# A change to a kernel

A Trainium2 kernel in raw Bass. Each change is traced through the code before it is run; then its result is given, and at the end why.

## The inputs

From the reference program:

~~~python
D_MODEL = 2048
BATCH = 1
SEQ = 256
DEPTH = 2
N_EVEN = (DEPTH + 1) // 2
N_ODD = DEPTH // 2
A_HEAD_DIM = 64
A_HEADS = D_MODEL // 128
A_KV_HEADS = A_HEADS // 8
A_WIDTH = A_HEADS * A_HEAD_DIM
A_KV_WIDTH = A_KV_HEADS * A_HEAD_DIM
WINDOW = 128
A_BLOCK = 128
ROPE_THETA = 10000.0
B_HEAD_DIM = 128
B_HEADS = (D_MODEL // 2) // B_HEAD_DIM
B_WIDTH = B_HEADS * B_HEAD_DIM
B_CHUNK = 16
LB_FLOOR = 1e-30
C_HEAD_DIM = 128
C_HEADS = D_MODEL // C_HEAD_DIM
C_WIDTH = C_HEADS * C_HEAD_DIM
C_BLOCK = 128
EVEN_SPLITS = [A_WIDTH, A_KV_WIDTH, A_KV_WIDTH, A_WIDTH, B_WIDTH, B_WIDTH, B_WIDTH, B_WIDTH]
EVEN_IN = sum(EVEN_SPLITS)
EVEN_MIX = A_WIDTH + B_WIDTH
ODD_IN = 4 * C_WIDTH
EPS = 1e-6
HEAD_DIM = 128
N_HEADS = D_MODEL // HEAD_DIM
BRANCH_WIDTH = N_HEADS * HEAD_DIM
DSWA_PATTERNS = ((128, 1), (512, 4), (2048, 16))
N_GROUPS = 3
DSWA_QBLOCK = 128
MOBA_BLOCK = 256
MOBA_TOPK = 3
MOBA_QCHUNK = 16
N_MIXERS = 2
N_A = (DEPTH + 1) // 2
N_B = DEPTH // 2
NEG = -1e30
def setup_inputs(seed=0):
    out = dict(first_inputs(seed))
    for name, value in second_inputs(seed + 1).items():
        if name != "x":
            out[name + "_2"] = value
    return out
def setup_inputs(seed=0):
    import zlib
    import numpy as np
    out = dict(_drawn_inputs(seed))
    spreads = {}
    factors = {'ln_even': 4.323,
     'q_norm_a': 8.0,
     'k_norm_a': 8.0,
     'sinks_a': 8.0,
     'g_norm_b': 6.285,
     'ln_odd': 5.235,
     'norm_w_2': 8.0,
     'mod_b_2': 5.685,
     'final_norm_w_2': 2.843}
    for name, (base, spread) in spreads.items():
        noise = np.random.default_rng([zlib.crc32(name.encode()), seed]).standard_normal(out[name].shape)
        drawn = base * np.exp(spread * noise) if base else spread * noise
        out[name] = __import__('jax').numpy.asarray(drawn.astype(out[name].dtype))
    for name, factor in factors.items():
        out[name] = (out[name] * factor).astype(out[name].dtype)
    return out
~~~

## The kernel

This version passes the check below. Parts that the changes do not touch are left out, as marked.

~~~python
from contextlib import ExitStack
from dataclasses import dataclass, field
import numpy as np
import concourse.bass as bass
from concourse import mybir
F32 = mybir.dt.float32
F32R = mybir.dt.float32r
U32 = mybir.dt.uint32
ALU = mybir.AluOpType
ACT = mybir.ActivationFunctionType
AXIS_X = mybir.AxisListType.X
P = 128
SEQ = 256
TILES = SEQ // P
D = 2048
KT = D // P
CHUNK = 512
UNIT_K = 2
UNIT = UNIT_K * CHUNK
PAIRS = KT // UNIT_K
H_RING = PAIRS + 1
HPC = CHUNK // P
EPS = 1e-6
LAYERS = 4
A_DIM, A_HEADS, A_KV = 64, 16, 2
B_HEADS = 8
HEADS = 16
LB_FLOOR = 1e-30
LN_SHIFT = 50
NEG = -1e30
RAW_N, SPLIT_N, SLOT_N = 5, 4, 12
AHEAD = 3
HEAD_PAIRS = 2
FIRST = 1024
FOLD = 32
WIDE_K, WIDE = 2 * UNIT_K, CHUNK // 2
QUAD = 4
MOVES = QUAD * QUAD
TURN = UNIT // QUAD
AQ, AK, AV, AG = 0, 1024, 1152, 1280
BQ, BF, BI, BG = 2304, 3328, 4352, 5376
C_IDENT, C_ONES, C_EPS, C_FIXED = 0, P, 2 * P, 2 * P + 1
E_LEVEL, E_WINDOW, E_COS, E_SIN, E_TABLES = 0, 7 * P, 9 * P, 9 * P + 64, 10 * P
E_QK_NORM, E_G_NORM, E_ALL = 10 * P, 11 * P, 12 * P
M_STICK, M_TRI, M_ODD = 0, 3 * P, 4 * P
M_DIL, M_MOBA, M_SECOND = 0, 8 * P, 10 * P
MASK_W = max(M_ODD, M_SECOND)
LEVELS = [1, 2, 4, 8, 16, 32, 64]
FAR = 1e30
SLOPES = [float(np.exp2(np.float32(-8.0) * np.float32(i) / np.float32(HEADS))) for i in range(1, HEADS + 1)]
V_LN_EVEN, V_NORM, V_C, V_LB, V_LN_ODD = 0, KT, 3 * KT, 4 * KT, 4 * KT + B_HEADS
V_ROWS = 5 * KT + B_HEADS
EXP_LN = "natural_log_exp_and_others"
# ... lines 54 to 69 left out
        same = (p // (2 * s)) == (c // (2 * s))
# ... lines 71 to 90 left out
    def __init__(self, engine):
        self.engine, self.seen = engine, {}
    def wait_ge(self, sem, n):
        if n > self.seen.get(sem.name, 0):
            self.seen[sem.name] = n
            self.engine.wait_ge(sem, n)
class Steps:
    def __init__(self, sem):
        self.sem, self.n = sem, 0
    def one(self):
        self.n += 1
        return 1
class Tables:
    def __init__(self, act):
        self.act, self.held = act, None
    def exp_ln(self):
        if self.held != EXP_LN:
            self.act.preload_act_table_set(EXP_LN)
            self.held = EXP_LN
    def other(self):
        self.held = None
def up(a, s):
    return a.rearrange("p (b two s) -> p b two s", two=2, s=s)[:, :, 1, :]
def down(a, s):
    return a.rearrange("p (b two s) -> p b two s", two=2, s=s)[:, :, 0, :]
def columns(c):
    return slice(c * CHUNK, (c + 1) * CHUNK)
@dataclass
class Chunk:
# ... lines 120 to 127 left out
    slot: int = -1
    func: object = ACT.Copy
    scale: float = 1.0
    col: int = 0
    last: int = -1
    out_n: int = 0
    psum_sem: object = None
    psum_n: int = 0
    gate_n: int = 0
    feature_n: int = 0
    tail: bool = False
    unit_k: int = UNIT_K
    wide_n: int = 0
    turn_n: int = 0
    scaled: bool = False
    plain: bool = False
    part: int = 0
    after_av: int = 0
    after_pv: int = 0
    after_gate: int = 0
    after_fold: int = 0
    after_rot: int = 0
    after_hgrn: int = 0
@dataclass
class Unit:
    n: int
    chunk: Chunk
    pair: int
    k0: int
    first: bool
    last: bool
    fine: int = 0
@dataclass
class Item:
# ... lines 162 to 178 left out
    h_free: int = 0
    ready: int = 0
    fine: int = 0
    dve_n: int = 0
# ... lines 183 to 187 left out
ORDER = ["rows", "squares", "split", "mod_start", "mod", "unit", "evac", "turn", "resid", "sum", "row", "gate", "mod_fold", "mod_cols",
# ... lines 189 to 191 left out
    def __init__(self):
        self.units = []
        self.chunks = []
        self.slots = {}
        self.slot_of = {}
        self.ready = {}
        self.fetches = []
    def at(self, slot, kind, **fields):
        item = fields.pop("item", None) or Item(**fields)
        self.slots.setdefault(slot, []).append((kind, item))
        return item
    def chunk(self, layer, phase, w, col0, form, to, **fields):
        c = Chunk(len(self.chunks), layer, phase, w, col0, form, to, **fields)
        self.chunks.append(c)
        return c
    def run(self, chunk, pairs=range(PAIRS)):
        for i, pair in enumerate(pairs):
            self.units.append(Unit(len(self.units), chunk, pair, pair * UNIT_K, i == 0, i == PAIRS - 1))
        chunk.last = len(self.units) - 1
    def wide(self, layer, phase, w, col0, **fields):
        return [self.chunk(layer, phase, w, col0 + part * WIDE, "wide", "slot", width=WIDE, unit_k=WIDE_K, part=part, **fields)
                for part in range(2)]
    def run_wide(self, chunks):
        for c in chunks:
            for i in range(KT // WIDE_K):
                self.units.append(Unit(len(self.units), c, 2 * i + 1, i * WIDE_K, i == 0, i == KT // WIDE_K - 1))
            c.last = len(self.units) - 1
# ... lines 219 to 236 left out
def out_projection(plan, layer, w, order):
    cs = []
    for c in range(D // CHUNK):
        ch = plan.chunk(layer, 2 * layer + 1, w, c * CHUNK, "token", "resid", col=c * CHUNK)
        plan.run(ch, order)
        cs.append(ch)
    return cs
def window_items(plan, group, start, step):
    for n in range(16):
        s = int(start + n * step)
        it = plan.at(s, "qk", layer=0, group=group, head=group * 8 + n // 2, tile=n % 2, banks=(0,), t_banks=(1,), o_bank=2)
        plan.at(s + 1, "ex", item=it)
        plan.at(s + 2, "tr", item=it)
        plan.at(s + 3, "pv", item=it)
    return s + 3
def hgrn_items(plan, group, start, step):
    for stage, after in enumerate((0, 1, 3, 4, 6)):
        plan.at(start + after, "hg_soft", group=group, stage=stage)
    for stage, after in ((0, 2), (2, 4), (3, 7)):
# ... lines 256 to 258 left out
        at = int(s + 1 + n * step)
# ... lines 260 to 268 left out
        it = plan.at(h, "ho", group=group, tile=tile, banks=(3,))
# ... lines 270 to 272 left out
def soft_items(plan, layer, group, start, step):
    for n in range(HPC * TILES):
        s = int(start + n * step)
        split = layer == 2
        it = plan.at(s, "qk", layer=layer, group=group, head=group * HPC + n // 2, tile=n % 2,
                     banks=(n % 2,), t_banks=(2,) if split else (2 + n % 2,), o_bank=3 if split else 2 + n % 2)
        plan.at(s + 1, "ex", item=it)
        plan.at(s + 2, "tr", item=it)
        plan.at(s + (4 if split else 3), "pv", item=it)
    return s + (4 if split else 3)
def stick_items(plan, group, start, step):
    for n in range(HPC):
        s = int(start + n * step)
        it = plan.at(s, "z", layer=1, group=group, head=group * HPC + n, banks=(n % 2,), t_banks=(2,), o_bank=3)
        plan.at(s + 1, "zp", item=it)
        plan.at(s + 3, "rc", item=it)
        plan.at(s + 4, "wm", item=it)
        plan.at(s + 6, "av", item=it)
    return s + 6
def gates(plan, chunks, done):
    slots = [max(ch.last, after) + 1 for ch, after in zip(chunks, done)]
    order = sorted(range(len(chunks)), key=lambda i: slots[i])
    for n, i in enumerate(order):
        chunks[i].gate_n = 4 * chunks[i].layer + n + 1
        plan.at(slots[i], "gate", layer=chunks[i].layer, chunk=chunks[i])
    return slots
# ... lines 299 to 304 left out
        free = h["last"][m - H_RING] + 1 if m >= H_RING else 0
        slot = boundary + 0.1 + 0.2 * p if p < HEAD_PAIRS else first + p - HEAD_PAIRS
        if layer == 1:
            slot = max(free, first - PAIRS + 2) if p < PAIRS - 2 else first + p - PAIRS + 3
        it = plan.at(slot, "hin", layer=layer, pair=p, n=m, banks=(m % 4,), h_free=free)
# ... lines 310 to 317 left out
    ready = {}
# ... lines 319 to 321 left out
    before = 0
    for p in out_order:
        m = len(h["last"])
        free = h["last"][m - H_RING] + 1 if m >= H_RING else 0
        slot = max(ready[p][0] + 2, free, before + 1)
        before = slot
# ... lines 328 to 333 left out
    layer, third = divmod(j, 3)
    plan.at(lo - 3, "mod_start", third=j, ready=lo - 3)
    for i in range(2 * KT):
        slot = lo + (hi - lo) * i // (2 * KT)
# ... lines 338 to 345 left out
def make_plan(t, s):
    plan = Plan()
# ... lines 348 to 351 left out
    outs = out_projection(plan, 0, t["w_out_even"][0], order)
    plan.ready.update({"kv": kv, "f": f, "q": q, "i": i, "aq": aq})
    it = plan.at(kv.last + 1, "rot", group=2, stage=0)
    plan.at(kv.last + 2, "rot_norm", item=it)
# ... lines 356 to 358 left out
    it = plan.at(kv.last + 7, "keysT", banks=(0,))
    plan.at(kv.last + 8, "kT_copy", item=it)
    e, done = 0, []
# ... lines 362 to 367 left out
        it = plan.at(r, "rot", group=g, stage=0)
# ... lines 369 to 373 left out
            plan.at(max(r + 7, e + 1) + part + 1, "qT_copy", item=it)
        e = window_items(plan, g, max(r + 10, e + 4), (1.5, 2)[g])
        done.append(e)
    gated = gates(plan, zs, done)
    for g in range(2):
        zs[2 + g].after_gate = zs[g].gate_n
    ends.append(outs[-1].last)
    halves(plan, 0, zs, gated, order, -1, h)
    w = t["w_in_odd"][0]
    qkv, zs = [], []
    for g in range(4):
        a = 3 * (g % 2)
        c0 = g * CHUNK
        free = max(0, (g - 1) * HPC)
        q = plan.chunk(1, 2, w, c0, "turn", "slot", slot=a, scaled=True, after_av=free)
        k = plan.chunk(1, 2, w, D + c0, "turn", "slot", slot=a + 1, plain=True, after_av=free)
        v = plan.chunk(1, 2, w, 2 * D + c0, "token", "slot", slot=a + 2, after_av=free)
        for c in (q, k, v):
            plan.run(c)
        qkv.append((q, k, v))
    for g in range(4):
        zs.append(plan.chunk(1, 2, w, 3 * D + g * CHUNK, "token", "slot", slot=6 + g % 2, func=ACT.Silu, col=g * CHUNK,
                             after_gate=4 + g - 1 if g > 1 else 0))
        plan.run(zs[-1])
    outs = out_projection(plan, 1, t["w_out_odd"][0], range(PAIRS))
    done = [stick_items(plan, g, qkv[g][1].last + 7, 5) for g in range(4)]
    plan.slot_of.update({(1, g, key): c.slot for g in range(4) for key, c in zip("qkv", qkv[g])})
    plan.ready.update({(1, g): qkv[g] for g in range(4)})
    gated = gates(plan, zs, done)
    halves(plan, 1, zs, gated, range(PAIRS), ends[-1], h)
    ends.append(outs[-1].last)
    plan.at(outs[0].last, "masks")
    w = t["a_w_in_2"][0]
    qkv, zs, j = [], [], 0
    for g in range(4):
        qkv.append([])
        for k in (2, 0, 1, 3, 4, 5, 6, 7, 8):
            free = HPC * TILES * ((j - 11) // 9 + 1) if j >= 11 else 0
            place = dict(slot=j % 11, after_pv=32 + free if free else 0)
            c = plan.chunk(2, 4, w, k * D + g * CHUNK, "token" if k % 3 == 2 else "turn", "slot", plain=k % 3 == 0, **place)
            plan.run(c)
            plan.slot_of[2, g, "qkv"[k % 3], k // 3] = c.slot
            qkv[-1].append(c)
            j += 1
    for g in range(4):
        zs.append(plan.chunk(2, 4, w, 9 * D + g * CHUNK, "token", "slot", slot=11, func=ACT.Silu, col=g * CHUNK,
                             after_gate=8 + g if g else 0, after_fold=0 if g else 8))
        plan.run(zs[-1])
    outs = out_projection(plan, 2, t["a_w_out_2"][0], range(PAIRS))
    plan.ready.update({(2, g): (qkv[g][-2], qkv[g][-1]) for g in range(4)})
    done = [soft_items(plan, 2, g, qkv[g][-1].last + 2, 2) for g in range(4)]
    gated = gates(plan, zs, done)
    halves(plan, 2, zs, gated, range(PAIRS), ends[-1], h)
    ends.append(outs[-1].last)
    w = t["b_w_in_2"][0]
    qkv, zs = [], []
    for g in range(4):
        a = 3 * (g % 2)
        c0 = g * CHUNK
        free = 64 + (g - 1) * HPC * TILES if g > 1 else 0
        q = plan.chunk(3, 6, w, c0, "turn", "slot", slot=a, plain=True, after_pv=free)
        k = plan.chunk(3, 6, w, D + c0, "turn", "slot", slot=a + 1, after_pv=free)
        v = plan.chunk(3, 6, w, 2 * D + c0, "token", "slot", slot=a + 2, after_pv=free)
        for c in (q, k, v):
            plan.run(c)
        qkv.append((q, k, v))
        for key, c in zip("qkv", qkv[-1]):
            plan.slot_of[3, g, key, 0] = c.slot
    for g in range(4):
        zs.append(plan.chunk(3, 6, w, 3 * D + g * CHUNK, "token", "slot", slot=6 + g % 2, func=ACT.Silu, col=g * CHUNK,
                             after_gate=12 + g - 1 if g > 1 else 0))
        plan.run(zs[-1])
    outs = out_projection(plan, 3, t["b_w_out_2"][0], range(PAIRS))
    plan.ready.update({(3, g): (qkv[g][1], qkv[g][2]) for g in range(4)})
    done = [soft_items(plan, 3, g, qkv[g][2].last + 2, 2) for g in range(4)]
    gated = gates(plan, zs, done)
# ... lines 450 to 458 left out
    for c in plan.chunks:
        if c.to == "slot":
            plan.at(c.last + 1, "evac", chunk=c)
            if c.form == "turn":
                plan.at(c.last + 1, "turn", chunk=c)
        else:
            c.tail = c.last in ends[1:]
# ... lines 466 to 481 left out
        slot = u.n - AHEAD
        if slot < 0:
            slot = -1 + 0.2 * u.n
        elif slot in ends[1:]:
# ... lines 486 to 491 left out
    plan.chunks.sort(key=lambda c: c.last)
# ... lines 493 to 513 left out
                c.psum_sem, c.psum_n = (s.evac_done if b.to == "slot" else s.x_done), b.out_n
    held = {}
    count = {}
    def use(it, kind, banks, sem, n):
        it.before[kind] = [held[b] for b in banks if b in held]
        for b in banks:
            held[b] = Use(sem, n)
    order = sorted(plan.slots)
    walk = []
    for slot in order:
        walk += sorted(plan.slots[slot], key=lambda w: ORDER.index(w[0]))
    plan.walk = walk
    for kind, it in walk:
# ... lines 527 to 586 left out
    plan.h_index = h["index"]
    ring = [None] * RAW_N
    for kind, it in walk:
# ... lines 590 to 596 left out
    plan.raw = {}
    for j, (u, it, _) in enumerate(plan.fetches):
        key = ("unit", u.n) if u else ("mod", it.n)
        plan.raw[key] = (j % RAW_N, j // RAW_N + 1)
class Memory:
    def __init__(self, nc, ctx):
        def sb(name, shape, dt=F32):
            return ctx.enter_context(nc.sbuf_tensor(name, shape, dt))
# ... lines 605 to 610 left out
        self.slots = [sb(f"slot{i}", [P, TILES * CHUNK]) for i in range(SLOT_N)]
# ... lines 612 to 631 left out
        self.proj = [ctx.enter_context(nc.psum_tensor(f"proj{i}", [P, 2 * CHUNK], F32)) for i in range(2)]
        self.att = ctx.enter_context(nc.psum_tensor("att", [P, 4 * CHUNK], F32))
# ... lines 634 to 645 left out
    def bank(self, b, lo=0, hi=CHUNK):
        return self.att[:, b * CHUNK + lo:b * CHUNK + hi]
    def halves(self, place):
        return self.h[:, place, :, 0, :], self.h[:, place, :, 1, :]
    def in_tiles(self, a):
        return a.rearrange("p (k a n) -> p k a n", k=UNIT_K, a=TILES)
    def in_order(self, h, layer):
        if layer == 2:
            return h.rearrange("p k (n a) -> p k a n", a=TILES)
        return h.rearrange("p k (a n) -> p k a n", a=TILES)
    def col(self, row):
        return self.vec[:, row:row + 1]
    def rstd(self, tile):
        return self.row_rstd[:, 1, tile:tile + 1]
    def query_rstd(self, tile):
        return self.row_rstd[:, 2, tile:tile + 1]
    def lb(self, i):
        return self.lb_vec[:, i * B_HEADS:(i + 1) * B_HEADS]
    def half(self, c):
        return self.feature(c.slot)[:, 2 * c.part:2 * c.part + 2, :]
    def val(self, it):
        return self.slots[4][:, it.n % 2 * CHUNK:(it.n % 2 + 1) * CHUNK].rearrange("p (k n) -> p k n", k=UNIT_K)
    def token(self, i):
        return self.slots[i][:, :].rearrange("p (a n) -> p a n", a=TILES)
    def feature(self, i):
        return self.slots[i][:, :].rearrange("p (h n) -> p h n", h=HPC)
    def stationary(self, i, h, tile):
        return self.slots[i][:, :].rearrange("p (t h n) -> p t h n", t=TILES, h=HPC)[:, tile, h, :]
    def moving(self, i, h):
        return self.slots[i][:, :].rearrange("p (a t h j) -> p t h a j", a=QUAD, t=TILES, h=HPC)[:, :, h, :, :]
    def turn_into(self, c, a):
        if c.plain:
            return self.slots[c.slot][:, :].rearrange("p (b a j) -> p b a j", a=QUAD, j=FOLD)[:, :, a, :]
        return self.slots[c.slot][:, a * TURN:(a + 1) * TURN].rearrange("p (b j) -> p b j", j=FOLD)
    def keys(self):
        return self.slots[2][:, :].rearrange("p (g v n) -> p g v n", g=A_KV, v=2)
    def head_rstd(self, group):
        lo, n = ((0, 16), (16, 16), (0, 4))[group]
        return self.head_sums[:, :, lo:lo + n]
    def prob(self, it):
        if it.layer == 0:
            r = (it.n % 4) * 256
            total = (it.tile + 1) * P
            return self.mod_acc[:, r:r + total], self.mod_acc[:, 1024 + r:1024 + r + total]
        depth, total = (3, 4 * P) if it.layer == 2 else (4, (it.tile + 1) * P)
        r = (it.n % depth) * (1536 // depth)
        return self.work_a[:, r:r + total], self.work_b[:, r:r + total]
    def stick(self, it):
        r = (it.n % 2) * 768
        return (self.work_a[:, r:r + 384], self.work_a[:, r + 384:r + 768],
                self.work_b[:, r:r + 384], self.work_b[:, r + 384:r + 768])
    def stat(self, it):
        return [self.stats[:, it.n % 4, j:j + 1] for j in range(5)]
    def hgrn(self):
        return [self.slots[6 + j] for j in range(6)]
class Signals:
    def __init__(self, nc, ctx):
        def sem(name):
            return ctx.enter_context(nc.semaphore(name))
# ... lines 705 to 720 left out
        self.diag_ready = sem("diag_ready")
        self.row_mm = sem("row_mm")
        self.row_ready = sem("row_ready")
        self.xn_dve = sem("xn_dve")
        self.xn_act = sem("xn_act")
        self.h_mm_first = sem("h_mm_first")
        self.h_hi_first = sem("h_hi_first")
        self.h_first = sem("h_first")
        self.val_first = sem("val_first")
        self.val_ready = sem("val_ready")
        self.sums_clear = sem("sums_clear")
        self.tail_done = sem("tail_done")
        self.x_tail = sem("x_tail")
        self.evac_feature = sem("evac_feature")
        self.stage_full = sem("stage_full")
        self.turn_landed = sem("turn_landed")
        self.query_scale = sem("query_scale")
        self.wide_half = sem("wide_half")
        self.hi_ready = sem("hi_ready")
        self.lo_dve = sem("lo_dve")
        self.h_mm = sem("h_mm")
        self.h_hi = sem("h_hi")
        self.h_done = sem("h_done")
        self.evac_done = sem("evac_done")
        self.x_done = sem("x_done")
        self.gated = sem("gated")
        self.mod_done = sem("mod_done")
        self.mod_folded = sem("mod_folded")
        self.mod_mm = sem("mod_mm")
        self.mod_vec_ready = sem("mod_vec_ready")
        self.gate_part = sem("gate_part")
# ... lines 752 to 759 left out
        self.rden_ready = sem("rden_ready")
        self.z_done = sem("z_done")
        self.z_soft = sem("z_soft")
        self.logsig = sem("logsig")
# ... lines 764 to 812 left out
        self.pool_step = sem("pool_step")
# ... lines 814 to 831 left out
def tensor_unit(pe, w, m, s, plan, u):
# ... lines 833 to 852 left out
    if c.form == "wide":
        xs = [m.h[:, plan.h_index[c.phase, u.pair - 1 + kk // UNIT_K] % H_RING, kk % UNIT_K, :, :] for kk in range(WIDE_K)]
        blocks = [(slice(b * P, (b + 1) * P), b * CHUNK) for b in range(WIDE // P)]
        for kk, x in enumerate(xs):
            for ws, at in blocks:
                pe.matmul(ps[:, at:at + CHUNK], hi[:, kk, ws], x.rearrange("p two n -> p (two n)"),
                          start=u.first and kk == 0, stop=False)
        w.wait_ge(s.lo_dve, u.n + 1)
        for kk, x in enumerate(xs):
            for ws, at in blocks:
                done = pe.matmul(ps[:, at:at + SEQ], lo[:, kk, ws], x[:, 0, :], start=False,
                                 stop=u.last and kk == WIDE_K - 1)
        done.then_inc(s.unit_done, 1)
        return
    for kk in range(c.unit_k):
        if u.fine and kk == 1:
            w.wait_ge(s.h_done, plan.h_index[c.phase, u.pair] + 1)
        start, stop = u.first and kk == 0, u.last and kk == c.unit_k - 1
        if c.form in ("token", "turn"):
            pair = u.pair - (c.unit_k - 1 - kk) // UNIT_K
            x_hi, x_lo = (h[:, kk % UNIT_K, :] for h in m.halves(plan.h_index[c.phase, pair] % H_RING))
            for tile in range(TILES):
                o = ps[:, tile * CHUNK:tile * CHUNK + c.width]
                xs = slice(tile * P, (tile + 1) * P)
                pe.matmul(o, x_hi[:, xs], hi[:, kk, :], start=start, stop=False)
                pe.matmul(o, x_hi[:, xs], lo[:, kk, :], start=False, stop=False)
                done = pe.matmul(o, x_lo[:, xs], hi[:, kk, :], start=False, stop=stop)
        else:
            for b in range(HPC):
                o = ps[:, b * SEQ:(b + 1) * SEQ]
                ws = slice(b * P, (b + 1) * P)
                pe.matmul(o, hi[:, kk, ws], x_hi[:, kk, :], start=start and b % 2 == 0, stop=False)
                pe.matmul(o, hi[:, kk, ws], x_lo[:, kk, :], start=False, stop=False)
                done = pe.matmul(o, lo[:, kk, ws], x_hi[:, kk, :], start=False, stop=stop and b % 2 == 1)
    done.then_inc(s.unit_done, 1)
def tensor_qk(pe, w, m, s, plan, it):
    keys = (it.tile + 1) * P
    if it.layer == 0:
        w.wait_ge(s.keys_t, 1)
        w.wait_ge(s.query_t, 2 * (it.group + 1))
        w.wait_ge(s.small_landed, 80)
        q = m.feature(5)[:, it.head % 8 // 2, it.tile * P:(it.tile + 1) * P]
        k = m.keys()[:, it.group, it.head % 2, 0:keys]
        pe.matmul(m.bank(it.banks[0], 0, keys), q, k, start=True, stop=True).then_inc(s.qk_done, 1)
        return
    w.wait_ge(s.turn_landed, 16 * MOVES * plan.ready[it.layer, it.group][0].turn_n)
    h = it.head % HPC
    own = slice(it.tile, it.tile + 1)
    blocks = [(0, slice(0, it.tile + 1), 0)]
    if it.layer == 2:
        blocks = [(0, slice(0, TILES), 0), (1, own, SEQ), (2, own, SEQ + P)]
    for g, tiles, at in blocks:
        q = m.stationary(plan.slot_of[it.layer, it.group, "q", g], h, it.tile)
        k = m.moving(plan.slot_of[it.layer, it.group, "k", g], h)[:, tiles, :, :]
        o = m.bank(it.banks[0], at, at + (tiles.stop - tiles.start) * P)
        done = pe.matmul(o.rearrange("p (t a j) -> p t a j", a=QUAD, j=FOLD), q, k, start=True, stop=True)
    done.then_inc(s.qk_done, 1)
def tensor_pv(pe, w, m, s, plan, it):
    prob_t = m.prob(it)[1]
    w.wait_ge(s.prob_t, it.n + 1)
    o = m.bank(it.o_bank, 0, P) if it.layer == 0 else m.bank(it.o_bank, 256, 256 + P)
    blocks = [(0, 0), (0, 1), (1, it.tile), (2, it.tile)] if it.layer == 2 else [(0, kt) for kt in range(it.tile + 1)]
    if it.layer:
        w.wait_ge(s.evac_done, plan.ready[it.layer, it.group][1].out_n)
    for b, (g, kt) in enumerate(blocks):
        if it.layer == 0:
            v = m.token(0)[:, kt, A_KV * A_DIM:2 * A_KV * A_DIM]
        else:
            h = it.head % HPC
            v = m.token(plan.slot_of[it.layer, it.group, "v", g])[:, kt, h * P:(h + 1) * P]
        done = pe.matmul(o, prob_t[:, b * P:(b + 1) * P], v, start=b == 0, stop=b == len(blocks) - 1)
    done.then_inc(s.pv_done, 1)
def tensor_stick(pe, w, m, s, plan, kind, it):
    h = it.head % HPC
    n = it.n
    soft, plus, logsig, weights = m.stick(it)
    q = m.moving(plan.slot_of[1, it.group, "q"], h)
    k = [m.stationary(plan.slot_of[1, it.group, "k"], h, tile) for tile in range(TILES)]
    v = m.token(plan.slot_of[1, it.group, "v"])[:, :, h * P:(h + 1) * P]
    if kind == "z":
        w.wait_ge(s.turn_landed, 16 * MOVES * plan.ready[1, it.group][1].turn_n)
        z = m.bank(it.banks[0], 0, 3 * P).rearrange("p (t a j) -> p t a j", a=QUAD, j=FOLD)
        pe.matmul(z[:, 0:2, :, :], k[0], q, start=True, stop=True)
        pe.matmul(z[:, 2, :, :], k[1], q[:, 1, :, :], start=True, stop=True).then_inc(s.z_done, 1)
    elif kind == "rc":
        w.wait_ge(s.plus_ready, n + 1)
        w.wait_ge(s.masks_landed, 16)
        rc = m.bank(it.t_banks[0], 0, 3 * P)
        pe.matmul(rc[:, 2 * P:3 * P], m.tri, plus[:, 2 * P:3 * P], start=True, stop=True)
        pe.matmul(rc[:, 0:2 * P], m.tri, plus[:, 0:2 * P], start=True, stop=False)
        pe.matmul(rc[:, P:2 * P], m.ones, plus[:, 2 * P:3 * P], start=False, stop=True).then_inc(s.rc_done, 1)
    else:
        w.wait_ge(s.w_ready, n + 1)
        w.wait_ge(s.evac_done, plan.ready[1, it.group][2].out_n)
        o = m.bank(it.o_bank, 0, 2 * P)
        pe.matmul(o[:, 0:P], weights[:, 0:P], v[:, 0, :], start=True, stop=True)
        pe.matmul(o[:, P:2 * P], weights[:, P:2 * P], v[:, 0, :], start=True, stop=False)
        pe.matmul(o[:, P:2 * P], weights[:, 2 * P:3 * P], v[:, 1, :], start=False, stop=True).then_inc(s.av_done, 1)
def tensor_hgrn(pe, w, m, s, plan, kind, it):
    F, Q, I, T, K, S = m.hgrn()
    work = [m.work_a, m.work_b][it.stage % 2]
    if kind == "hg_mm":
# ... lines 955 to 957 left out
        else:
            w.wait_ge(s.hg_kin, it.group + 1)
            w.wait_ge(s.evac_done, plan.ready["q"][it.group].out_n)
        for h in range(HPC):
            cols = slice(h * SEQ + it.tile * P, h * SEQ + (it.tile + 1) * P)
            if it.stage < len(LEVELS):
                size = LEVELS[it.stage]
                later = m.bank(it.banks[0], h * P // 2, (h + 1) * P // 2).rearrange("p (b s) -> p b s", s=size)
                done = pe.matmul(later, work[:, cols], up(work[:, cols], size), start=True, stop=True)
            else:
                done = pe.matmul(m.bank(it.banks[0], h * P, (h + 1) * P), K[:, cols], Q[:, cols], start=True, stop=True)
        done.then_inc(s.hg_mm, 1)
    elif kind == "hg_cross":
        w.wait_ge(s.hg_q, 8 * it.group + 8)
        w.wait_ge(s.hg_k, 8 * it.group + 8)
        for h in range(HPC):
            done = pe.matmul(m.bank(3, h * P, (h + 1) * P), m.work_b[:, h * SEQ:h * SEQ + P],
                             m.work_b[:, h * SEQ + P:(h + 1) * SEQ], start=True, stop=True)
        done.then_inc(s.cross_mm, 1)
    else:
        w.wait_ge(s.selected, 16 * (it.group + 1))
        w.wait_ge(s.cross_ready, it.group + 1)
        w.wait_ge(s.evac_done, plan.ready["i"][it.group].out_n)
        cross = m.work_b[:, 1024:1536]
        v = m.token(8)
        for h in range(HPC):
            hs = slice(h * P, (h + 1) * P)
            own = T[:, it.tile * CHUNK + h * P:it.tile * CHUNK + (h + 1) * P]
            done = pe.matmul(m.bank(3, h * P, (h + 1) * P), own, v[:, it.tile, hs], start=True, stop=it.tile == 0)
            if it.tile == 1:
                done = pe.matmul(m.bank(3, h * P, (h + 1) * P), cross[:, hs], v[:, 0, hs], start=False, stop=True)
        done.then_inc(s.ho_mm, 1)
MOD_MM = (1, 2, 6, 7, 8, 12)
def tensor_program(pe, m, s, plan):
    w = Once(pe)
    for kind, it in plan.walk:
# ... lines 994 to 1030 left out
        elif kind == "hout":
            w.wait_ge(s.gated, it.ready)
            for j in range(UNIT_K):
                k = it.pair * UNIT_K + j
# ... lines 1035 to 1070 left out
        elif kind == "mod_cols":
            w.wait_ge(s.mod_folded, 2 * it.n)
            pe.matmul(m.bank(3, 0, D // FOLD), m.fold_ones, m.mod_fold, start=True, stop=True).then_inc(s.mod_mm, 1)
        elif kind == "mod_gate":
            w.wait_ge(s.mod_done, 2 * KT * (it.third + 1))
            pe.matmul(m.bank(it.banks[0]), m.ones, m.mod_acc[:, columns(it.part)], start=True, stop=True).then_inc(s.mod_mm, 1)
def scalar_hgrn(act, w, m, s, plan, kind, it, own, tables):
    if kind in ("hg_soft", "hg_exp"):
        tables.exp_ln()
    F, Q, I, T, K, S = m.hgrn()
# ... lines 1081 to 1121 left out
def scalar_program(act, m, s, plan, t, out):
    w = Once(act)
    tables = Tables(act)
    own = Steps(s.act_step)
    act.dma_start(m.ln_rows[0:KT, :], t["ln_even"].rearrange("l (k p) -> (l k) p", p=P)).then_inc(s.ln_landed, 16)
    at = 0
# ... lines 1128 to 1131 left out
    for kind, it in plan.walk:
# ... lines 1133 to 1139 left out
        elif kind == "evac" and (it.chunk.out_n or it.chunk.wide_n):
            c = it.chunk
            w.wait_ge(s.unit_done, c.last + 1)
            w.wait_ge(s.av_done, c.after_av)
            w.wait_ge(s.pv_done, c.after_pv)
            w.wait_ge(s.gated, c.after_gate)
            w.wait_ge(s.mod_folded, c.after_fold)
# ... lines 1147 to 1213 left out
        elif kind == "hin":
# ... lines 1215 to 1217 left out
            if it.fine:
                rest = 1
                w.wait_ge(s.val_first, it.layer - 1)
                act.activation(hi[:, 0, :], val[:, 0, :], ACT.Copy).then_inc(s.h_hi_first, 1)
            w.wait_ge(s.val_ready, it.ready)
            act.activation(hi[:, rest:, :], val[:, rest:, :], ACT.Copy).then_inc(s.h_hi, 1)
        elif kind == "hout":
# ... lines 1225 to 1250 left out
        elif kind == "z":
            tables.exp_ln()
            soft = m.stick(it)[0]
            w.wait_ge(s.z_done, it.n + 1)
            w.wait_ge(s.logsig, it.n - 1)
            act.activation(soft, m.bank(it.banks[0], 0, 3 * P), ACT.Abs).then_inc(s.act_step, own.one())
# ... lines 1257 to 1299 left out
def ring_free(it):
    first, depth = {0: (0, 4), 2: (32, 3), 3: (64, 4)}[it.layer]
    return max(it.n - depth + 1, first)
# ... lines 1303 to 1373 left out
    src = m.token(0 if keys else 3)
# ... lines 1375 to 1428 left out
def vector_hgrn(dve, w, m, s, plan, kind, it, own):
    F, Q, I, T, K, S = m.hgrn()
    g = it.group
    heads = [(slice(h * SEQ, (h + 1) * SEQ), g * HPC + h) for h in range(HPC)]
    if kind == "hg_soft" and it.stage == 0:
        w.wait_ge(s.evac_feature, plan.ready["f"][g].feature_n)
        w.wait_ge(s.hg_done, g)
        dve.scalar_tensor_tensor(out=T[:, :], in0=F[:, :], scalar=-1.0, in1=F[:, :], op0=ALU.mult,
# ... lines 1437 to 1475 left out
    elif kind == "hg_mm":
# ... lines 1477 to 1488 left out
        else:
            mask = m.ident.bitcast(U32).unsqueeze(1).to_broadcast([P, HPC, P])
            dst = half.rearrange("p (h n) -> p h n", h=HPC)
            src = m.bank(it.banks[0]).rearrange("p (h n) -> p h n", h=HPC)
        dve.copy_predicated(dst, mask, src).then_inc(s.selected, 1)
    elif kind == "ho_sum":
        n = 2 * g + it.tile + 1
# ... lines 1496 to 1498 left out
    elif kind == "ho_scale":
        n = 2 * g + it.tile + 1
        c0 = A_HEADS * A_DIM + g * CHUNK
        w.wait_ge(s.ho_rstd, n)
        w.wait_ge(s.small_landed, 80)
        for h in range(HPC):
            at = it.tile * HPC + h
            o = Q[:, at * P:(at + 1) * P]
            last = dve.scalar_tensor_tensor(out=m.mixed[:, it.tile, c0 + h * P:c0 + (h + 1) * P], in0=o,
                                            scalar=m.hgrn_sums[:, 1, at:at + 1], in1=m.g_norm, op0=ALU.mult, op1=ALU.mult)
        if it.tile == TILES - 1:
# ... lines 1510 to 1512 left out
def vector_program(dve, m, s, plan):
    w = Once(dve)
    own = Steps(s.dve_step)
    squares_at = 0
    for kind, it in plan.walk:
# ... lines 1518 to 1523 left out
            dve.tensor_tensor(m.w_lo[ring][:, 0:size], m.raw[i][:, 0:size], m.w_hi[ring][:, 0:size].bitcast(F32),
                              ALU.subtract).then_inc(s.lo_dve, 1)
        elif kind == "rows":
            w.wait_ge(s.rows_mm, 1)
            dve.tensor_copy(m.vec[:, 0:KT], m.bank(3, 0, KT)).then_inc(s.vec_ready, 1)
        elif kind == "rows2":
            w.wait_ge(s.rows_mm, 2)
            dve.tensor_copy(m.vec[:, KT:V_ROWS], m.bank(3, 0, V_ROWS - KT)).then_inc(s.vec_ready, 1)
        elif kind == "evac" and it.chunk.turn_n:
            c = it.chunk
            src = m.proj[c.n % 2]
            if c.layer < 2:
                src = m.slots[c.slot]
                w.wait_ge(s.evac_done, c.out_n)
            w.wait_ge(s.unit_done, c.last + 1)
            w.wait_ge(s.turn_landed, 16 * MOVES * (c.turn_n - 1))
            blocks = "p (b g j) -> p b g j"
            dve.transpose(m.stage[:, :].rearrange("p (g b j) -> p b g j", g=QUAD, j=FOLD),
                          src[:, :].rearrange(blocks, g=QUAD, j=FOLD)).then_inc(s.stage_full, 1)
        elif kind == "evac" and it.chunk.feature_n:
            c = it.chunk
            w.wait_ge(s.unit_done, c.last + 1)
            w.wait_ge(s.row_ready, min(c.layer, 1) + 1)
            w.wait_ge(s.av_done, c.after_av)
            w.wait_ge(s.pv_done, c.after_pv)
            w.wait_ge(s.hg_done, c.after_hgrn)
            if c.form == "wide":
                sums = m.proj[c.n % 2][:, :].rearrange("p (b two n) -> p b two n", two=2, n=SEQ)
                w.wait_ge(s.wide_half, c.wide_n)
                done = dve.tensor_tensor(m.half(c), sums[:, :, 0, :], m.half(c), ALU.add)
                if c.layer < 2:
# ... lines 1555 to 1559 left out
                continue
            src = m.proj[c.n % 2][:, :].rearrange("p (h n) -> p h n", h=HPC)
            row = m.rstd_row.unsqueeze(1).to_broadcast([P, HPC, SEQ])
            dve.tensor_tensor(m.feature(c.slot), src, row, ALU.mult).then_inc(s.evac_feature, 1)
        elif kind == "squares" or kind == "resid":
            if kind == "squares":
                w.wait_ge(s.x_landed[it.n], 16)
            else:
                c = it.chunk
                xs = m.x_res[:, :, columns(it.n)]
                src = m.proj[c.n % 2][:, :].rearrange("p (a n) -> p a n", a=TILES)
                w.wait_ge(s.unit_done, c.last + 1 if not c.tail else 0)
                if c.tail:
                    for tile in range(TILES):
                        if tile == 0:
                            w.wait_ge(s.tail_done, it.layer)
                        else:
                            w.wait_ge(s.unit_done, c.last + 1)
                        part = src[:, tile, :]
                        if it.layer >= 2:
                            part = m.token(2)[:, tile, :]
                            w.wait_ge(s.gate_part, 4 * (it.layer - 1))
                            dve.tensor_tensor(part, src[:, tile, :], m.gate_row[:, columns(it.n)],
                                              ALU.mult).then_inc(s.dve_step, own.one())
                            w.wait_ge(s.dve_step, own.n)
# ... lines 1585 to 1590 left out
                elif it.layer < 2:
                    dve.tensor_tensor(xs, xs, src, ALU.add).then_inc(s.x_done, 1)
                else:
                    gate = m.gate_row[:, columns(it.n)].unsqueeze(1).to_broadcast([P, TILES, CHUNK])
                    w.wait_ge(s.gate_part, 4 * (it.layer - 1))
                    dve.tensor_tensor(m.token(2), src, gate, ALU.mult).then_inc(s.dve_step, own.one())
                    w.wait_ge(s.dve_step, own.n)
                    dve.tensor_tensor(xs, xs, m.token(2), ALU.add).then_inc(s.x_done, 1)
                w.wait_ge(s.x_done, c.out_n)
            lo, into = 0, it.n
# ... lines 1601 to 1627 left out
        elif kind == "hin":
# ... lines 1629 to 1645 left out
            else:
# ... lines 1647 to 1668 left out
                w.wait_ge(s.h_hi, it.n + 1)
                w.wait_ge(s.val_ready, it.ready)
                dve.tensor_tensor(lo[:, rest:, :], val[:, rest:, :], hi[:, rest:, :].bitcast(F32), ALU.subtract).then_inc(s.h_done, 1)
        elif kind == "hout":
# ... lines 1673 to 1686 left out
        elif kind == "mod_fold":
            if it.n == 1:
# ... lines 1689 to 1692 left out
                ones = m.mod_fold[:, 0:FOLD].unsqueeze(1).to_broadcast([P, P // FOLD, FOLD])
                dve.tensor_copy(m.fold_ones.rearrange("p (q f) -> p q f", f=FOLD), ones).then_inc(s.dve_step, own.one())
                w.wait_ge(s.dve_step, own.n)
            turned = m.slots[11]
            w.wait_ge(s.mod_done, 2 * KT * (it.third + 1))
            w.wait_ge(s.mod_mm, MOD_MM[it.third] - 1)
            dve.transpose(turned[:, :], m.mod_acc[:, it.half * UNIT:(it.half + 1) * UNIT]).then_inc(s.dve_step, own.one())
            w.wait_ge(s.dve_step, own.n)
            dve.tensor_reduce(m.mod_fold[:, it.half * UNIT // FOLD:(it.half + 1) * UNIT // FOLD],
                              turned[:, :].rearrange("p (j f) -> p j f", f=FOLD), AXIS_X, ALU.add).then_inc(s.mod_folded, 1)
            w.wait_ge(s.mod_folded, it.n)
        elif kind == "mod_cols":
# ... lines 1705 to 1715 left out
        elif kind == "gate":
# ... lines 1717 to 1727 left out
            out = m.mixed[:, :, c.col:c.col + CHUNK]
            dve.tensor_tensor(out, out, m.token(c.slot), ALU.mult).then_inc(s.gated, 1)
        elif kind in ("qk", "tr", "pv"):
            vector_softmax(dve, w, m, s, plan, kind, it, own)
# ... lines 1732 to 1777 left out
def gpsimd_program(pool, m, s, plan, t):
    w = Once(pool)
    own = Steps(s.pool_step)
    pool.memset(m.slots[2][:, :], 0.0).then_inc(s.key_zero, 1)
    pool.memset(m.square_sums[:, :, D // CHUNK:D // CHUNK + 1], 0.0)
    pool.memset(m.square_sums[:, :, D // CHUNK + 1:D // CHUNK + 2], EPS)
    pool.memset(m.power[:, :], -0.5).then_inc(s.sums_clear, 1)
    w.wait_ge(s.x_landed[1], 16)
    pool.dma_start(m.sinks[:, :], t["sinks_a"][0].partition_broadcast(P)).then_inc(s.small_landed, 16)
    pool.dma_start(m.qk_norm[:, 0:A_DIM], t["q_norm_a"][0].partition_broadcast(P)).then_inc(s.small_landed, 16)
    pool.dma_start(m.qk_norm[:, A_DIM:2 * A_DIM], t["k_norm_a"][0].partition_broadcast(P)).then_inc(s.small_landed, 16)
    pool.dma_start(m.g_norm, t["g_norm_b"][0].partition_broadcast(P)).then_inc(s.small_landed, 16)
    pool.dma_start(m.even_tables[:, 0:E_TABLES], t["even_tables"][:, :]).then_inc(s.small_landed, 16)
    pool.dma_start(m.masks[:, :], t["masks"][0]).then_inc(s.masks_landed, 16)
    F, Q, I, T, K, S = m.hgrn()
    for kind, it in plan.walk:
        if kind == "hg_soft" and it.stage == 0:
            w.wait_ge(s.hg_done, it.group)
            pool.memset(S[:, :], 0.0).then_inc(s.hg_zero, 1)
        elif kind == "hg_soft" and it.stage == 3:
            w.wait_ge(s.hg_pre, it.group + 1)
            pool.memset(T[:, :], 0.0).then_inc(s.hg_tzero, 1)
        elif kind == "mod_start":
            w.wait_ge(s.pv_done, 32)
            w.wait_ge(s.unit_done, it.ready)
            if it.third:
                w.wait_ge(s.mod_mm, MOD_MM[it.third - 1])
            layer, third = divmod(it.third, 3)
            pool.memset(m.mod_acc[:, :], 0.0).then_inc(s.pool_step, own.one())
            w.wait_ge(s.pool_step, own.n)
            pool.dma_start(m.mod_acc[0:1, :], t["mod_b_2"][layer:layer + 1, third * D:(third + 1) * D]).then_inc(s.bias_landed, 16)
        elif kind == "sum":
            w.wait_ge(s.rstd_sum, it.layer + 1)
            w.wait_ge(s.sums_clear, 1)
            pool.tensor_tensor(m.row_rstd[:, 1, :], m.row_rstd[:, 0, :], m.power[:, :], ALU.pow).then_inc(s.rstd_ready, 1)
            if it.layer == 1:
                w.wait_ge(s.rstd_ready, 2)
                pool.tensor_scalar(m.row_rstd[:, 2, :], m.row_rstd[:, 1, :], float(P) ** -0.5, None,
                                   ALU.mult).then_inc(s.query_scale, 1)
        elif kind == "turn":
            c = it.chunk
            w.wait_ge(s.stage_full, c.turn_n)
            w.wait_ge(s.av_done, c.after_av)
            w.wait_ge(s.pv_done, c.after_pv)
            for a in range(QUAD):
                for g in range(QUAD):
                    src = m.stage[a * FOLD:(a + 1) * FOLD, g * TURN:(g + 1) * TURN].rearrange("p (b j) -> p b j", j=FOLD)
                    pool.dma_start(m.turn_into(c, a)[g * FOLD:(g + 1) * FOLD, :, :], src).then_inc(s.turn_landed, 16)
        elif kind == "rot_norm":
            sums = m.head_rstd(it.group)
            n = sums.shape[2]
            w.wait_ge(s.rot_sum, it.n)
            w.wait_ge(s.sums_clear, 1)
            pool.tensor_scalar(sums[:, 1, :], sums[:, 0, :], EPS, None, ALU.add).then_inc(s.pool_step, own.one())
            w.wait_ge(s.pool_step, own.n)
            pool.tensor_tensor(sums[:, 1, :], sums[:, 1, :], m.power[:, 0:1].to_broadcast([P, n]), ALU.pow).then_inc(s.rot_rstd, 1)
        elif kind == "ho_norm":
            sums = m.hgrn_sums[:, :, it.tile * HPC:(it.tile + 1) * HPC]
            w.wait_ge(s.ho_sum, 2 * it.group + it.tile + 1)
            w.wait_ge(s.sums_clear, 1)
            pool.tensor_scalar(sums[:, 1, :], sums[:, 0, :], EPS, None, ALU.add).then_inc(s.pool_step, own.one())
            w.wait_ge(s.pool_step, own.n)
            pool.tensor_tensor(sums[:, 1, :], sums[:, 1, :], m.power[:, 0:1].to_broadcast([P, HPC]), ALU.pow).then_inc(s.ho_rstd, 1)
        elif kind == "masks":
            w.wait_ge(s.w_ready, HEADS)
            pool.dma_start(m.masks[:, :], t["masks"][1]).then_inc(s.masks_landed, 16)
        elif kind == "final_row":
            w.wait_ge(s.mod_mm, MOD_MM[5])
            pool.dma_start(m.mod_acc[:, :], t["final_norm_w_2"][:].partition_broadcast(P)).then_inc(s.final_landed, 16)
def sync_program(sp, m, s, plan, t, out):
    w = Once(sp)
# ... lines 1849 to 1851 left out
    for j, (u, mod, before) in enumerate(plan.fetches):
# ... lines 1853 to 1857 left out
        if u is not None:
            c = u.chunk
            src = c.w[u.k0 * P:(u.k0 + c.unit_k) * P, c.col0:c.col0 + c.width].rearrange("(k p) n -> p k n", p=P)
            dst = m.raw[i][:, 0:c.unit_k * c.width].rearrange("p (k n) -> p k n", k=c.unit_k)
        else:
            layer, third = divmod(mod.third, 3)
            at = third * D + mod.half * UNIT
            src = t["mod_w_2"][layer, mod.k * P:(mod.k + 1) * P, at:at + UNIT]
            dst = m.raw[i][:, :]
        sp.dma_start(dst, src).then_inc(s.raw_landed[i], 16)
    w.wait_ge(s.final_ready, 2)
    sp.dma_start(out[0, 0:P, FIRST:D], m.mixed[:, 0, FIRST:D]).then_inc(s.out_landed, 16)
# ... lines 1870 to 1874 left out
def two_blocks_kernel(nc, t, out):
    with ExitStack() as ctx:
        m = Memory(nc, ctx)
        s = Signals(nc, ctx)
        plan = make_plan(t, s)
        block = ctx.enter_context(nc.Block())
        @block.sync
        def _(sp):
            sync_program(sp, m, s, plan, t, out)
        @block.tensor
        def _(pe):
            tensor_program(pe, m, s, plan)
        @block.scalar
        def _(act):
            scalar_program(act, m, s, plan, t, out)
        @block.vector
        def _(dve):
            vector_program(dve, m, s, plan)
        @block.gpsimd
        def _(pool):
            gpsimd_program(pool, m, s, plan, t)
_INS = ["x", "ln_even", "w_in_even", "q_norm_a", "k_norm_a", "sinks_a", "lower_bounds", "g_norm_b",
        "w_out_even", "ln_odd", "w_in_odd", "w_out_odd", "c_2", "norm_w_2", "mod_w_2", "mod_b_2",
        "a_w_in_2", "a_w_out_2", "b_w_in_2", "b_w_out_2", "final_norm_w_2"]
def kernel(**inputs):
# ... lines 1900 to 1904 left out
    for name, a in [(n, inputs[n]) for n in _INS] + [("fixed", fixed), ("even_tables", even), ("masks", masks)]:
        a = np.ascontiguousarray(a)
        arrays[f"in_{name}"] = a
        args[name] = nc.dram_tensor(f"in_{name}", a.shape, mybir.dt.from_np(a.dtype), kind="ExternalInput").ap()
    out = nc.dram_tensor("out_0", (1, SEQ, D), F32, kind="ExternalOutput").ap()
# ... lines 1910 to 1913 left out
~~~

## The check

Each version is built for the chip and then run in the instruction-level simulator with its race detector on. The run must end, and the outputs must be finite and agree with the reference within bounds. A version can fail by a data race, a semaphore race, a deadlock, NaN or inf, wrong values, a read of memory that it has not written, or a refusal by the build. The simulator fills memory that was never written with NaN and refuses most reads of bytes that still belong to an earlier tile.

## Change 1, to the kernel above

~~~diff
--- before.py
+++ after.py
@@ -35,7 +35,6 @@
 FOLD = 32
 WIDE_K, WIDE = 2 * UNIT_K, CHUNK // 2
 QUAD = 4
-MOVES = QUAD * QUAD
 TURN = UNIT // QUAD
 AQ, AK, AV, AG = 0, 1024, 1152, 1280
 BQ, BF, BI, BG = 2304, 3328, 4352, 5376
@@ -140,7 +139,6 @@
     wide_n: int = 0
     turn_n: int = 0
     scaled: bool = False
-    plain: bool = False
     part: int = 0
     after_av: int = 0
     after_pv: int = 0
@@ -386,7 +384,7 @@
         c0 = g * CHUNK
         free = max(0, (g - 1) * HPC)
         q = plan.chunk(1, 2, w, c0, "turn", "slot", slot=a, scaled=True, after_av=free)
-        k = plan.chunk(1, 2, w, D + c0, "turn", "slot", slot=a + 1, plain=True, after_av=free)
+        k = plan.chunk(1, 2, w, D + c0, "turn", "slot", slot=a + 1, after_av=free)
         v = plan.chunk(1, 2, w, 2 * D + c0, "token", "slot", slot=a + 2, after_av=free)
         for c in (q, k, v):
             plan.run(c)
@@ -410,7 +408,7 @@
         for k in (2, 0, 1, 3, 4, 5, 6, 7, 8):
             free = HPC * TILES * ((j - 11) // 9 + 1) if j >= 11 else 0
             place = dict(slot=j % 11, after_pv=32 + free if free else 0)
-            c = plan.chunk(2, 4, w, k * D + g * CHUNK, "token" if k % 3 == 2 else "turn", "slot", plain=k % 3 == 0, **place)
+            c = plan.chunk(2, 4, w, k * D + g * CHUNK, "token" if k % 3 == 2 else "turn", "slot", **place)
             plan.run(c)
             plan.slot_of[2, g, "qkv"[k % 3], k // 3] = c.slot
             qkv[-1].append(c)
@@ -431,7 +429,7 @@
         a = 3 * (g % 2)
         c0 = g * CHUNK
         free = 64 + (g - 1) * HPC * TILES if g > 1 else 0
-        q = plan.chunk(3, 6, w, c0, "turn", "slot", slot=a, plain=True, after_pv=free)
+        q = plan.chunk(3, 6, w, c0, "turn", "slot", slot=a, after_pv=free)
         k = plan.chunk(3, 6, w, D + c0, "turn", "slot", slot=a + 1, after_pv=free)
         v = plan.chunk(3, 6, w, 2 * D + c0, "token", "slot", slot=a + 2, after_pv=free)
         for c in (q, k, v):
@@ -672,11 +670,9 @@
     def stationary(self, i, h, tile):
         return self.slots[i][:, :].rearrange("p (t h n) -> p t h n", t=TILES, h=HPC)[:, tile, h, :]
     def moving(self, i, h):
-        return self.slots[i][:, :].rearrange("p (a t h j) -> p t h a j", a=QUAD, t=TILES, h=HPC)[:, :, h, :, :]
+        return self.slots[i][:, :].rearrange("p (t h n) -> p t h n", t=TILES, h=HPC)[:, :, h, :]
     def turn_into(self, c, a):
-        if c.plain:
-            return self.slots[c.slot][:, :].rearrange("p (b a j) -> p b a j", a=QUAD, j=FOLD)[:, :, a, :]
-        return self.slots[c.slot][:, a * TURN:(a + 1) * TURN].rearrange("p (b j) -> p b j", j=FOLD)
+        return self.slots[c.slot][:, :].rearrange("p (b a j) -> p b a j", a=QUAD, j=FOLD)[:, :, a, :]
     def keys(self):
         return self.slots[2][:, :].rearrange("p (g v n) -> p g v n", g=A_KV, v=2)
     def head_rstd(self, group):
@@ -733,7 +729,7 @@
         self.x_tail = sem("x_tail")
         self.evac_feature = sem("evac_feature")
         self.stage_full = sem("stage_full")
-        self.turn_landed = sem("turn_landed")
+        self.turned = sem("turned")
         self.query_scale = sem("query_scale")
         self.wide_half = sem("wide_half")
         self.hi_ready = sem("hi_ready")
@@ -895,7 +891,7 @@
         k = m.keys()[:, it.group, it.head % 2, 0:keys]
         pe.matmul(m.bank(it.banks[0], 0, keys), q, k, start=True, stop=True).then_inc(s.qk_done, 1)
         return
-    w.wait_ge(s.turn_landed, 16 * MOVES * plan.ready[it.layer, it.group][0].turn_n)
+    w.wait_ge(s.turned, plan.ready[it.layer, it.group][0].turn_n)
     h = it.head % HPC
     own = slice(it.tile, it.tile + 1)
     blocks = [(0, slice(0, it.tile + 1), 0)]
@@ -903,9 +899,9 @@
         blocks = [(0, slice(0, TILES), 0), (1, own, SEQ), (2, own, SEQ + P)]
     for g, tiles, at in blocks:
         q = m.stationary(plan.slot_of[it.layer, it.group, "q", g], h, it.tile)
-        k = m.moving(plan.slot_of[it.layer, it.group, "k", g], h)[:, tiles, :, :]
+        k = m.moving(plan.slot_of[it.layer, it.group, "k", g], h)[:, tiles, :]
         o = m.bank(it.banks[0], at, at + (tiles.stop - tiles.start) * P)
-        done = pe.matmul(o.rearrange("p (t a j) -> p t a j", a=QUAD, j=FOLD), q, k, start=True, stop=True)
+        done = pe.matmul(o.rearrange("p (t n) -> p t n", n=P), q, k, start=True, stop=True)
     done.then_inc(s.qk_done, 1)
 def tensor_pv(pe, w, m, s, plan, it):
     prob_t = m.prob(it)[1]
@@ -930,10 +926,10 @@
     k = [m.stationary(plan.slot_of[1, it.group, "k"], h, tile) for tile in range(TILES)]
     v = m.token(plan.slot_of[1, it.group, "v"])[:, :, h * P:(h + 1) * P]
     if kind == "z":
-        w.wait_ge(s.turn_landed, 16 * MOVES * plan.ready[1, it.group][1].turn_n)
-        z = m.bank(it.banks[0], 0, 3 * P).rearrange("p (t a j) -> p t a j", a=QUAD, j=FOLD)
-        pe.matmul(z[:, 0:2, :, :], k[0], q, start=True, stop=True)
-        pe.matmul(z[:, 2, :, :], k[1], q[:, 1, :, :], start=True, stop=True).then_inc(s.z_done, 1)
+        w.wait_ge(s.turned, plan.ready[1, it.group][1].turn_n)
+        z = m.bank(it.banks[0], 0, 3 * P).rearrange("p (t n) -> p t n", n=P)
+        pe.matmul(z[:, 0:2, :], k[0], q, start=True, stop=True)
+        pe.matmul(z[:, 2, :], k[1], q[:, 1, :], start=True, stop=True).then_inc(s.z_done, 1)
     elif kind == "rc":
         w.wait_ge(s.plus_ready, n + 1)
         w.wait_ge(s.masks_landed, 16)
@@ -1536,7 +1532,7 @@
                 src = m.slots[c.slot]
                 w.wait_ge(s.evac_done, c.out_n)
             w.wait_ge(s.unit_done, c.last + 1)
-            w.wait_ge(s.turn_landed, 16 * MOVES * (c.turn_n - 1))
+            w.wait_ge(s.turned, c.turn_n - 1)
             blocks = "p (b g j) -> p b g j"
             dve.transpose(m.stage[:, :].rearrange("p (g b j) -> p b g j", g=QUAD, j=FOLD),
                           src[:, :].rearrange(blocks, g=QUAD, j=FOLD)).then_inc(s.stage_full, 1)
@@ -1819,10 +1815,20 @@
             w.wait_ge(s.stage_full, c.turn_n)
             w.wait_ge(s.av_done, c.after_av)
             w.wait_ge(s.pv_done, c.after_pv)
-            for a in range(QUAD):
-                for g in range(QUAD):
+            for turn in range(QUAD):
+                for a in range(QUAD):
+                    g = (a + turn) % QUAD
                     src = m.stage[a * FOLD:(a + 1) * FOLD, g * TURN:(g + 1) * TURN].rearrange("p (b j) -> p b j", j=FOLD)
-                    pool.dma_start(m.turn_into(c, a)[g * FOLD:(g + 1) * FOLD, :, :], src).then_inc(s.turn_landed, 16)
+                    done = pool.tensor_copy(m.turn_into(c, a)[g * FOLD:(g + 1) * FOLD, :, :], src)
+                    if a < QUAD - 1:
+                        done.then_inc(s.pool_step, own.one())
+                if turn < QUAD - 1:
+                    done.then_inc(s.pool_step, own.one())
+                    w.wait_ge(s.pool_step, own.n)
+                else:
+                    done.then_inc(s.turned, 1)
+                    w.wait_ge(s.pool_step, own.n)
+                    w.wait_ge(s.turned, c.turn_n)
         elif kind == "rot_norm":
             sums = m.head_rstd(it.group)
             n = sums.shape[2]
~~~

### Trace

1. The diff, hunk by hunk.
- `MOVES` is removed (constant 16).
- `Chunk.plain` is removed.
- Layer 1 `k`, layer 2 chunks and layer 3 `q` lose the `plain=` argument; slots are unchanged.
- `moving` now views a slot as `p (t h n)`, shape [128, 2, 128]; `turn_into` always uses the `p (b a j)` view.
- Semaphore `turn_landed` is renamed `turned`.
- `tensor_qk`: waits `turned >= turn_n`; `k` is sliced in 3-D; the PSUM bank view becomes `p t n`.
- `tensor_stick` "z": the same wait, and 3-D views of `z` and `q`.
- DVE "evac": waits `turned >= turn_n - 1` before writing `m.stage`.
- GpSimd "turn": 16 DMAs become 16 `pool.tensor_copy` from `m.stage` into `m.slots[c.slot]`, incrementing `pool_step` and `turned`.

2. Removed names. The printed uses of `MOVES` were three waits, all rewritten. Those of `turn_landed` were the definition, three waits and the increment, all rewritten. `plain` was read only in `turn_into`. Further uses could only sit in lines that are left out.

3. Layout. TURN = 1024 // 4 = 256, so b = 256 / 32 = 8 = TILES × HPC. `src` is [32, 8, 32]; the destination `turn_into(c, a)[g*32:(g+1)*32]` is [32, 8, 32]. Destination column = b·128 + a·32 + j. With b = tile·4 + h, the new `moving` reads column t·512 + h·128 + n, with n = a·32 + j. The old moving view gave (t, a, j) for the same element, and the output view `p (t a j)` put it in column t·128 + a·32 + j, which is what `p (t n)` gives. The data reach the same PSUM columns. Shapes: layer 2 block 0 has o [128, 2, 128] and k [128, 2, 128], 256 columns; `z[:, 2, :]` and `q[:, 1, :]` are both [128, 128].

4. Loop coverage. g = (a + turn) % 4. Turn 0 gives (a, g) = (0,0), (1,1), (2,2), (3,3). Turn 1 gives (0,1), (1,2), (2,3), (3,0). Turn 2 gives (0,2), (1,3), (2,0), (3,1). Turn 3 gives (0,3), (1,0), (2,1), (3,2). All 16 pairs occur once. Destinations are disjoint: partitions 32g..32g+31, columns ≡ a·32..a·32+31 within each 128. No copy writes what another writes, and none writes `m.stage`.

5. Is the new operand legal? Both operands are SBUF fp32, starting at partitions 0, 32, 64 or 96, with the partition taken from dim 0. The later steps are 128 and 1 elements (dst) or 32 and 1 (src), inside the row. In turns 1 to 3 the source starts at partition 32a and the destination at 32g with g ≠ a, for example turn 1, a = 0: read partitions 0–31, write 32–63. The Trainium skill, GPSIMD Engine Reference, says core k works on partitions 16k..16k+15 for ordinary compute, and that its extended reach serves addressing, not elementwise work. It also says the cores can move data across partitions. Whether a Pool `tensor_copy` may shift quadrants, the Trainium skill does not say outright. This stays open as a build risk; it cannot be closed from the printed lines.

6. Semaphore counts in one chunk, with `own.n` = N at entry. Turn 0: a = 0, 1, 2 increment `pool_step` to N+3, then a = 3 takes the `turn < QUAD - 1` increment, N+4, and the engine waits for N+4. Each instruction carries one increment. Turns 1 and 2 reach N+8 and N+12. Turn 3: a = 0, 1, 2 reach N+15; a = 3 increments `turned`. Then `wait_ge(pool_step, N+15)` and `wait_ge(turned, turn_n)` follow. Each wait names the full count issued so far, so only those increments can meet it. `turned` rises by 1 per chunk where `turn_landed` rose by 256, so the scaled waits agree: chunk 1 lets DVE pass at 0, and chunk 2's transpose waits for 1. The totals are 8 + 24 + 8 = 40 chunks and 600 extra `pool_step` counts; the old semaphore reached 10240.

7. What does `turned >= turn_n` prove to PE and DVE? The increment sits on copy (turn 3, a = 3) alone. Copies of turns 0–2 are behind the waits at N+4, N+8 and N+12, so they finished before it began. Copies (3,0), (3,1), (3,2) are issued just before it with no wait between. They signal `pool_step`, and only GpSimd waits on that, after the `turned` increment has been attached. The Trainium skill, GPSIMD Engine Reference, warns that consecutive Pool instructions are no barrier between Q7 cores: each core starts the next instruction when its own share is done. Copy (3,3) reads partitions 96–127 and writes 64–95. Copy (3,0) reads 0–31 and writes 96–127; (3,1) reads 32–63 and writes 0–31; (3,2) reads 64–95 and writes 32–63. Against this, the same page says an instruction completes only when all eight cores report done, idle cores sending a dummy request, and the cores pop instructions from one queue. Each core therefore reaches (3,3) only after issuing its share of the earlier three. That orders the cores' work, but the page does not state that earlier writes have drained when a later instruction signals; it describes write completion per instruction.

8. Who is exposed? Layer 1, group 0: `k` is slot 1, turn_n 2. "z" waits `turned >= 2` and loads `k[0]`, all 128 partitions of slot 1, including bytes written by (3,0), (3,1), (3,2). The next DVE transpose waits `turned >= turn_n - 1` and overwrites `m.stage`, which those three copies read. Neither engine waits on `pool_step`. The order rests solely on in-order completion on the Pool queue. One indirect route exists: once a later chunk's `turned` fires, it lies behind the wait at N+15. That covers `q` in "z" (turn_n 1 under a wait for 2), but not the chunk named in the wait, nor the DVE overwrite. The earliest case is the transpose of chunk 2 under `turned >= 1`.

9. Slot reuse in layer 1. ACT evacuates into `m.slots[c.slot]`, DVE reads it, and the copies overwrite it after `stage_full >= turn_n`, which the transpose increments. In layers 2–3 the waits on `av_done` and `pv_done` are kept. This closes.

10. Deadlock. GpSimd now blocks until its own copies end, and these depend on nothing beyond the three waits already there. Later Pool items are delayed, not cycled. The lock shared with DVE lasts one instruction.

11. Weighing. Layout, counts and liveness hold. Two risks remain. The build could refuse the quadrant shift of step 5; it would come first, but no stated rule forces it. The missing semaphore path of steps 7–8 is visible in the printed lines for every turn chunk: three copies read `m.stage` and write the slot with no wait linking them to DVE or PE. It passes only if Pool completion counts as in order. The forecast is a data race, most likely the chunk 2 transpose writing `m.stage` against turn 3 copies of chunk 1.

Verdict before the run: it fails with a data race (chance of passing: 40 in 100).

### Result

The version passed the check. It also gave the right result on a Trainium2 chip.

## Why change 1 passed

A near version failed with a data race:

~~~text
RaceCondition: Serialization hazard (Pool instruction with Q7 core 0 writing SBUF partitions 32-47 then Pool instruction with Q7 core 2 writing SBUF partitions 32-47): the earlier instruction is Pool instruction #282 and engine Pool is only synchronized with Pool instructions through #268 when the current instruction issues; two Q7 cores both reading, or both writing, the same 16 SBUF partitions at the same time can corrupt data and hang the Pool engine (seen on trn2 hardware). Make the Pool engine wait for the earlier instruction's completion before it issues the current one.
Earlier instruction:
[cut]
~~~

From that version to this one:

~~~diff
--- before.py
+++ after.py
@@ -1816,9 +1816,18 @@
             w.wait_ge(s.av_done, c.after_av)
             w.wait_ge(s.pv_done, c.after_pv)
-            for a in range(QUAD):
-                for g in range(QUAD):
+            for turn in range(QUAD):
+                for a in range(QUAD):
+                    g = (a + turn) % QUAD
                     src = m.stage[a * FOLD:(a + 1) * FOLD, g * TURN:(g + 1) * TURN].rearrange("p (b j) -> p b j", j=FOLD)
                     done = pool.tensor_copy(m.turn_into(c, a)[g * FOLD:(g + 1) * FOLD, :, :], src)
-            done.then_inc(s.turned, 1)
+                    if a < QUAD - 1:
+                        done.then_inc(s.pool_step, own.one())
+                if turn < QUAD - 1:
+                    done.then_inc(s.pool_step, own.one())
+                    w.wait_ge(s.pool_step, own.n)
+                else:
+                    done.then_inc(s.turned, 1)
+                    w.wait_ge(s.pool_step, own.n)
+                    w.wait_ge(s.turned, c.turn_n)
         elif kind == "rot_norm":
             sums = m.head_rstd(it.group)
~~~

The most exposed place was the boundary between a chunk's copies and the next Pool compute instruction. The near version's message states the rule: two Q7 cores must not both write, or both read, the same 16 SBUF partitions at once. The hazard is real on trn2.

Cores are counted from the operand's start partition. Each copy spans 32 partitions from 0, 32, 64 or 96, so it runs on cores 0 and 1. "Core 0 writing SBUF partitions 32-47" is therefore a copy with g = 1. "Core 2" on 32-47 needs an operand that starts at 0 and is wider than 32 partitions, so it is not a copy. It is likely `pool.memset(m.mod_acc[:, :], 0.0)` or the "sum" `pool.tensor_tensor`; the message is cut before naming the pair. The two need not share bytes.

The near version ended the chunk with `done.then_inc(s.turned, 1)` and no wait. This version ends it with `w.wait_ge(s.pool_step, own.n)` and `w.wait_ge(s.turned, c.turn_n)`, so all 16 copies finish before Pool issues anything else. The DMAs of the original were not Pool compute instructions.

Among the copies, one core always serves a given 16 partitions, so the rotation of `g` and the waits between turns are likely unnecessary (not run).

The trace in hindsight. Steps 5 and 11 went wrong; the partition ranges and waits listed in steps 7 and 8 are right. Step 8 rightly says "The order rests solely on in-order completion on the Pool queue", but step 11 turned that open question into a forecast race. The doubt raised in step 7 leans on step 5's "core k works on partitions 16k..16k+15", which holds only for start partition 0. The slices `a * FOLD:(a + 1) * FOLD` and `g * FOLD:(g + 1) * FOLD` put every copy on cores 0 and 1. The Trainium skill, TensorE: Matmul & The Clock Gate, calls GPSIMD strict FIFO per Q7 core, so the copy carrying `turned` runs behind the three before it on the same cores. The detector raised nothing; the chip run was right but does not prove the order for every schedule.

No step examined the Pool instruction after the copies; step 6 only counted the two closing waits. The build refusal feared in step 5 did not occur. The counts hold: 40 chunks, 600, 10240.

To carry over. When Pool DMAs become Pool compute instructions on partition slices, count the Q7 cores from each operand's start partition. Where a neighbouring Pool instruction puts a different core on the same 16 partitions, look for a wait on the earlier one's completion.
